# A change to a kernel

A Trainium2 kernel in raw Bass. Each change is traced through the code before it is run; then its result is given, and at the end why.

## The inputs

From the reference program:

~~~python
D_MODEL = 1024
BATCH = 1
SEQ = 512
DEPTH = 1
N_GROUPS = 4
GROUP_WIDTH = D_MODEL // N_GROUPS
HEAD_DIM = 64
GROUP_HEADS = GROUP_WIDTH // HEAD_DIM
CONV_CH = GROUP_WIDTH
CONV_WIDTH = 3
NSA_HEADS = GROUP_HEADS
CMP_LEN = 32
CMP_STRIDE = 16
SLC_LEN = 64
N_SLC = 16
WINDOW = 512
CMP_HIDDEN = GROUP_WIDTH
MLA_HEADS = GROUP_HEADS
Q_LORA = 3 * GROUP_WIDTH // 4
KV_LORA = GROUP_WIDTH // 2
NOPE_DIM = HEAD_DIM
ROPE_DIM = HEAD_DIM // 2
V_DIM = HEAD_DIM
ROPE_THETA = 10000.0
SB_HEADS = GROUP_HEADS
N_BUCKETS = 32
MAX_DISTANCE = 128
D_FF = 4 * D_MODEL
Q_BLOCK = 128
EPS = 1e-6
A_SIZES = [CONV_CH] * 3
NSA_SIZES = [NSA_HEADS * HEAD_DIM] + [HEAD_DIM] * 6 + [3 * NSA_HEADS]
MLA_SIZES = [Q_LORA, KV_LORA, ROPE_DIM]
SB_SIZES = [SB_HEADS * HEAD_DIM] * 3
IN_SIZES = A_SIZES + NSA_SIZES + MLA_SIZES + SB_SIZES
IN_COLS = sum(IN_SIZES)
f32 = jnp.float32
RET_HEADS = 4
RET_DK = 128
RET_DV = 256
RET_CHUNK = 128
GLA_HEADS = 4
GLA_DK = 128
GLA_DV = 256
GLA_RANK = 16
def setup_inputs(seed=0):
    out = dict(first_inputs(seed))
    for name, value in second_inputs(seed + 1).items():
        if name != "x":
            out[name + "_2"] = value
    return out
def setup_inputs(seed=0):
    import zlib
    import numpy as np
    out = dict(_drawn_inputs(seed))
    spreads = {}
    factors = {'conv_b': 3.803,
     'nsa_q_norm': 7.627,
     'nsa_k_norm': 7.966,
     'mla_q_a_norm': 5.567,
     'mla_kv_norm': 3.912,
     'mla_q_norm': 6.123,
     'mla_k_norm': 5.59,
     'norm2_w': 2.71,
     'ret_norm_w_2': 28.0,
     'ret_norm_b_2': 64.0,
     'gla_b_alpha_2': 13.322,
     'gla_norm_w_2': 27.656,
     'attn_sinks_2': 45.512,
     'rel_bias': 3.444,
     'out_norm_w': 3.502,
     'norm_mix_pre_2': 4.314,
     'norm_mix_post_2': 8.0,
     'norm_ffn_pre_2': 7.184,
     'norm_ffn_post_2': 8.0}
    for name, (base, spread) in spreads.items():
        noise = np.random.default_rng([zlib.crc32(name.encode()), seed]).standard_normal(out[name].shape)
        drawn = base * np.exp(spread * noise) if base else spread * noise
        out[name] = __import__('jax').numpy.asarray(drawn.astype(out[name].dtype))
    for name, factor in factors.items():
        out[name] = (out[name] * factor).astype(out[name].dtype)
    return out
~~~

## The kernel

This version passes the check below. Parts that the changes do not touch are left out, as marked.

~~~python
from contextlib import ExitStack
import numpy as np
import concourse.bass as bass
from concourse import mybir
ALU = mybir.AluOpType
ACT = mybir.ActivationFunctionType
F32 = mybir.dt.float32
F32R = mybir.dt.float32r
AX = mybir.AxisListType.X
P = 128
T = 512
N_TAB = 2 * T
NT = T // P
D = 1024
KD = D // P
# ... lines 16 to 49 left out
def plan():
# ... lines 51 to 56 left out
    def together(names, src="h"):
# ... lines 58 to 60 left out
        ends = order[first:]
        del order[first:]
        return (lambda k0, k1: ("fmk", tuple(names), src, k0, k1)), ends
    def quarters(name, src="h"):
        def quarter(k):
            if k == 0:
                held.extend(together([name], src))
            order.append(held[0](k, k + 2))
            if k + 2 == KD:
                order.extend(held[1])
        held = []
        return [lambda k=k: quarter(k) for k in range(0, KD, 2)]
    def tm(name, ns, cols):
        return [lambda s=s: lin((name, "s", s), "tm", 1, name, cols, s, ns) for s in range(ns)]
    def sqs(key, n):
        return [("sq", key, c) for c in range(n)] + [("sq_parts", key)] * (key in IN_PARTS)
    def attention(pairs, lags=(0, 1, 2, 3)):
        n, steps = len(pairs), []
        for i in range(n + lags[-1]):
            for lag, stage in zip(lags, ("att_scores", "att_norm", "att_turn", "att_pv")):
                if 0 <= i - lag < n:
                    steps.append((stage, pairs[i - lag]))
        return steps
    def weave(main, filler):
        n, turned = 0, False
        for i, step in enumerate(main):
            put(step)
            turned |= step[0] == "att_turn"
            if step[0] == "att_pv" and step[1][0][0] in ("slc", "win") and main[i + 1:] and main[i + 1][0] == "att_scores":
                continue
            while n < len(filler) and n * len(main) < (i + 1) * len(filler):
                if turned and not callable(filler[n]) and filler[n][0] == "sb_scores" and step[0] in ("att_scores", "att_norm"):
                    break
                put(filler[n])
                n += 1
        for step in filler[n:]:
            put(step)
    def put(step):
        if callable(step):
            step()
        else:
            order.append(step)
    def F(name, src="h"):
        return lambda: fm(name, src)
    def run(steps):
        for step in steps:
            put(step)
    def down(name, nk, key):
        slots[name] = (sum(n for _, n in slots.values()), KD * nk // 8)
        for o in range(KD):
            order.append(("down", name, nk, o))
            if name in (("down1", LAST1), ("down2", LAST2)):
                steps = [("u", "pre_u", o)] * (key == "pre") + [("sq", key, o)]
                run(reversed(steps) if o == KD - 1 else steps)
                run([("sq_parts", key)] * (o == KD - 1 and key == "pre"))
    for c in range(KD + 3):
        run([("u", "n1", c)] * (c < KD) + [("sq", "n1", c - 3)] * (c >= 3))
    part, ends = together(("kvc", "ksw"))
    run([("fmk", ("kvc",), "h", 0, 4, "hi"), ("fmk", ("ksw",), "h", 0, 4, "hi"),
         ("fmk", ("kvc", "ksw"), "h", 0, 4, "lo"), part(4, KD)])
    def U(kv, s):
        return lambda: lin(("cmp", kv, s), "cmp_up", 1, kv, s)
# ... lines 123 to 130 stand in the diff
         F("sk1"), U(1, 2), U(1, 3), v1[0], v1[1], v1[2], ("cmp_turn_h", 0), v1[3]])
    filler = []
    for h in range(NH):
        lin4 = quarters((("ac", 0), ("au", 0), ("ab", 0), ("ac", 1))[h])
        filler += [("mla_qk", h), ("sq", ("mk", h), 0)] + lin4[:2] + [("sq", ("mq", h), 0), ("mla_rope_q", h),
                   ("norm", ("mk", h))] + lin4[2:] + [("norm", ("mq", h)), ("mla_scale", h)]
    def halves(kind, pair, qt):
        return tuple((kind, 2 * pair + hf, qt) for hf in range(2))
    first = attention([halves(kind, pair, qt) for pair in range(2) for qt in range(NT) for kind in ("slc", "win")])
    run([("cmp_down", 0), ("sq", "kcmp", 0), ("cmp_bias", 0), ("mla_v", 0)] + filler[:3] + [("norm", "kcmp"),
        ("cmp_apply", 0)] + filler[3:9] + [("cmp_scores", 0)] + filler[11:13] + first[0:1] + filler[13:14] + filler[9:10] + first[1:2] +
        filler[14:15] + [("cmp_turn", 0)] + first[2:3] + filler[15:16] + first[3:6] + filler[10:11] + filler[16:17] +
        filler[18:19] + filler[17:18])
    weave(first[6:], filler[19:])
    tiles = [(pair, kt) for pair in range(2) for kt in reversed(range(NT))]
    sbs = []
    for n in range(len(tiles) + 2):
        if n < len(tiles):
            sbs.append(("sb_scores",) + tiles[n])
        if n >= 2 and (n - 2) % NT == NT - 1:
            sbs.append(("sb_pv", tiles[n - 2][0]))
        if 1 <= n <= len(tiles):
            sbs.append(("sb_exp",) + tiles[n - 1])
    cut = len(sbs) - 7
    conv = quarters(("au", 1)) + quarters(("ab", 1))
    mixed = []
    for n in range(4):
        mixed += sbs[n:n + 1] + conv[2 * n:2 * n + 2]
    mixed += sbs[4:5] + sqs(("y", 0), 2) + sbs[5:6] + [("norm", ("y", 0))] + sqs(("y", 1), 2) + sbs[6:7]
    mixed += [("y_out", 0), ("norm", ("y", 1))] + sbs[7:8] + [("y_out", 1)] + sbs[8:cut]
    weave(attention([halves("mla", pair, qt) for pair in range(2) for qt in range(NT)]), mixed)
    order.append(("x_again", 0))
    def wout(cs, k0, k1):
        return ("fmk", tuple(("wout", c) for c in cs), "h", k0, k1)
    _, ends = together([("wout", c) for c in range(4)])
# ... lines 166 to 172 stand in the diff
    part, ends = together([("up1", 0, 0)])
    run([("use_h", "n2"), part(0, KD), ("norm", "n2"), ("st_norm", "n2")] + ends)
    for step in [step for step in order if step[0] == "sb_scores"]:
        at = order.index(step)
        end = order.index(("sb_exp",) + step[1:])
        scores = [n for n in range(at, end) if order[n][0] == "att_scores"]
        norms = [n for n in range(scores[0], end) if order[n][0] == "att_norm"] if scores else []
        order.insert((norms or scores or [at])[0] + 1, ("sb_soft",) + step[1:])
        order.insert(at + 1, ("sb_log",) + step[1:])
    def behind(step, moved):
        for m in moved:
            order.remove(m)
        at = order.index(step) + 1
        order[at:at] = moved
    behind(("sb_scores", 0, 0), [("att_pv", halves("mla", 0, 3)), ("att_turn", halves("mla", 1, 0)), ("sb_log", 0, 0)])
    behind(("sb_log", 1, 3), [("norm", ("y", 1))])
    behind(("sb_scores", 0, 3), [("att_pv", halves("win", 1, 3)), ("sb_log", 0, 3)])
    behind(("att_norm", halves("mla", 1, 1)), [("att_norm", halves("mla", 1, 2))])
    behind(("att_pv", halves("mla", 1, 0)), [("att_scores", halves("mla", 1, 3)), ("y_out", 0)])
    behind(("att_turn", halves("mla", 1, 1)), [("sq", ("y", 1), 0), ("sq", ("y", 1), 1)])
    behind(("sb_exp", 0, 1), [("norm", ("y", 0))])
# ... lines 194 to 199 stand in the diff
            run([("st_" + what, "n2") for what, at in (("sum", 1), ("split", N_ALONE - 1), ("x", N_ALONE - 1)) if c == at])
        for c in range(0, PARTS1[n], 2) if n else ():
            lin(("pair", n, c), "pair", 2)
        down(("down1", n), PARTS1[n], "pre")
        if n < LAST1:
            order.insert(len(order) - 2, ("st_pre", ("pair", n + 1, 0)))
    def branch(b, after_gates=(), whole=lambda name, src="h": [F(name, src)]):
        steps = whole(("gate", b, 0)) + whole(("gate", b, 1)) + list(after_gates)
        for m in range(KD):
            steps += whole(("br", b, m), "o")
            if m + 2 < KD:
                steps += whole(("gate", b, m + 2))
        return steps
    part, ends = together([("rq", 0)])
    run([("use_h", "pre_u"), part(0, KD), ("norm", "pre"), ("apply_h", "pre", "pre")] + ends)
    run([F(("rk", 0)), F(("rq", 1)), ("use_h", "pre")] + tm(("rv", 0), 4, 512))
    for h in range(4):
        run([("ret_scores", h, jt) for jt in range(NT)])
        if h:
            put(("ret_out", h - 1))
        run([F(("rg", h, 0)), ("ret_pv", h), F(("rg", h, 1))])
        if h < 3:
            run(sqs(("ret", h), 2) + ([F(("rq", h + 1))] if h else []) + [F(("rk", h + 1)), ("norm", ("ret", h))])
        if h == 1:
            run(tm(("rv", 1), 4, 512))
    steps = branch(0)
    run(sqs(("ret", 3), 2) + steps[:2] + [("norm", ("ret", 3)), ("ret_out", 3), F("ga"), F(("gq", 0))] +
        steps[2:] + tm(("gv", 0), 4, 512) + [("gla_decay", 0), F(("gk", 0)), ("gla_scale", 0)])
    for h in range(4):
        nxt = (("gq", h + 1), ("gk", h + 1)) if h < 3 else (("gate", 1, 0), ("wq", 0))
        run([F(("gg", h, 0)), F(("gg", h, 1)), ("gla_turn", h), ("gla_states", h)])
        if h < 3:
            put(("gla_decay", h + 1))
        if h:
            put(("gla_split", h - 1))
        run([F(nxt[0]), ("gla_chunks", h)])
        if h == 1:
            run(tm(("gv", 1), 4, 512))
        run(sqs(("gla", h), 2) + [F(nxt[1]), ("norm", ("gla", h))])
        if h < 3:
            put(("gla_scale", h + 1))
        put(("gla_out", h))
    put(("gla_split", 3))
    run([F(("wk", c)) for c in range(2)] + tm("wv", 2, 256))
    filler = branch(1, whole=quarters)[4:]
    for c, at in ((1, 0), (2, 3), (3, 5), (4, 8), (5, 10), (6, 13), (7, 15)):
        filler[4 * at:4 * at] = quarters(("wq", c))
    groups = [(c, g) for c in range(8) for g in range(2)]
    rounds = len(groups) + 2
    for i in range(rounds):
        here = filler[len(filler) * i // rounds:len(filler) * (i + 1) // rounds]
        if i >= 2:
            order.append(("swa_pv",) + groups[i - 2])
        if i < len(groups):
            order.append(("swa_scores",) + groups[i])
        run(here[:1])
        if i < len(groups):
            order.append(("swa_exp",) + groups[i])
        run(here[1:3])
# ... lines 259 to 262 left out
        run(here[3:])
    order.append(("swa_split", 0))
    run(branch(2))
    for c in range(KD - 1):
        run([F(("wout2", c), "m"), ("sq", "post", c)])
    fm(("wout2", KD - 1), "m")
    order[-1] = ("out_end", ("wout2", KD - 1))
    run([("sq", "post", KD - 1), ("norm", "post"), ("res_half", "post", 0, 0), ("res_half", "post", 1, 0),
# ... lines 271 to 273 left out
    for c in range(2, KD):
        run([("residual", "post", c + 1)] * (c + 1 < KD) + [("u", "fpre", c)])
    first, kept, late, freed = ("fg", 0, 0), ("fg", 0, 1), ("fu", 0, 1), ("fu", 0, 0)
    _, ends = together([first, freed, kept, late])
# ... lines 278 to 280 left out
    run(sqs("fpre", KD) + [("use_h", "fpre")] +
        [("fmk", four, "h", k, k + 1, side) for side in ("left", "right") for k in range(2)] +
        [("fmk", (freed, kept, late, first), "h", 2, KD), part(0, KD), third(0, KD), ("norm", "fpre")] +
        ends + end + end_up)
    for n in range(len(PARTS2)):
        for c in range(3, PARTS2[0]) if n == 0 else ():
            fm(("fg", n, c))
            fm(("fu", n, c))
            run([("st_" + what, "fpre") for what in ("norm", "all", "x")] if c == PARTS2[0] - 1 else [])
        for c in range(PARTS2[n]) if n else ():
            lin(("pair2", n, c), "pair", 2)
        down(("down2", n), PARTS2[n], "fpost")
        if n < LAST2:
            order.insert(len(order) - 2, ("st_pre", ("pair2", n + 1, 0)))
    order.append(("norm", "fpost"))
    order.append(("last_add", "fpost"))
    return order, slots
ORDER, SLOTS = plan()
N_SLOTS = sum(n for _, n in SLOTS.values())
WHOLE = [SLOTS[s[1]][0] for s in ORDER if s[0] == "cmp_up"]
EXTRA, FOURTH, LATE = SLOTS[("fg", 0, 0)][0], SLOTS[("wout", 3)][0], SLOTS[("fu", 0, 1)][0]
EARLY = {("wout2", 3): EXTRA, ("wout2", 5): LATE}
SPLIT = [i for i in range(N_SLOTS) if i not in WHOLE and i not in EARLY.values()]
for name, early in EARLY.items():
    SPLIT.insert(SPLIT.index(SLOTS[name][0]), early)
PAIRS = {SLOTS[step[1]][0]: step[1] for step in ORDER if step[0] == "pair"}
PAIR_LIST = list(PAIRS.values())
PHASES = {pre[1]: [p for p in PAIR_LIST if p[:2] == pre[1][:2]] for pre in ORDER if pre[0] == "st_pre"}
PHASE_OF = {p: pre for pre, pairs in PHASES.items() for p in pairs}
PAIRED = {(p[1], p[2] + e) for p in PAIR_LIST if p[0] == "pair" for e in range(2)}
FIRST_PAIR = {p[0]: p for p in reversed(PAIR_LIST)}
RING, BEHIND = {}, {}
def place_weights():
    on, at = [(0, None)] * (2 * SPL), 0
    for n, i in enumerate(SPLIT):
        if i in (EXTRA, FOURTH, LATE) or i - 1 in PAIRS:
            continue
        units = [(PAIRS[i], m) for m in range(7)] if i in PAIRS else [i]
        size = 1 if i in PAIRS else 2
        for m, unit in enumerate(units):
            at = (at + at % size) % (2 * SPL)
            before = max(on[at:at + size], key=lambda x: x[0])[1]
            if before is not None:
                BEHIND[unit] = before
            RING[unit] = at // size
            on[at:at + size] = [(8 * n + m + 1, unit)] * size
            at = (at + size) % (2 * SPL)
place_weights()
RING[EXTRA], RING[FOURTH], RING[LATE] = SPL, SPL + 1, SPL + 2
RAW_AT, RAW_USE, RAW_BEHIND = {}, {}, {}
def place_raw():
    free, users = list(range(RAW)), [[] for _ in range(RAW + 1)]
    for i in SPLIT:
        paired = i in PAIRS or i - 1 in PAIRS
        if paired and RAW not in free:
            free.insert(0, RAW)
        elif not paired and RAW in free:
            free.remove(RAW)
        b = free.pop(0)
        free.append(b)
        if users[b]:
            RAW_BEHIND[i] = users[b][-1]
        users[b].append(i)
        RAW_AT[i], RAW_USE[i] = b, len(users[b])
# ... lines 345 to 351 stand in the diff
    if step[0] in ("tm", "cmp_up") or step[0] == "fm" and step[1] not in TOGETHER:
        LAST_USE[SLOTS[step[1]][0]] = n
    elif step[0] == "fmk" and step[4] == KD:
        for name in step[1]:
            LAST_USE[SLOTS[name][0]] = n
    elif step[0] == "pair":
        LAST_USE.update({(step[1], m): n for m in range(7)})
    elif step[0] == "down":
        for g in range(step[3] * step[2], (step[3] + 1) * step[2]):
            LAST_USE[SLOTS[step[1]][0] + g // 8] = n
ACT_HI = range(SLOTS[("down2", 0)][0] + 3, SLOTS[("pair2", 1, 0)][0])
SOFT_AHEAD, SOFT_LEAD = {}, 6
CONV_AT = {SLOTS[("ab", c)][0] + 2: c for c in range(2)}
LAST_MLA = max(n for n, step in enumerate(ORDER) if step[0] == "att_scores" and step[1][0][0] == "mla")
for n, step in enumerate(ORDER):
    if step[0] == "sb_soft":
        ahead = next(i for i in SPLIT if i in BEHIND and LAST_USE[BEHIND[i]] > n - SOFT_LEAD or
                     i == FOURTH and LAST_MLA > n)
        SOFT_AHEAD.setdefault(ahead, []).append(step[1:])
UNNORMED = ("n1", "n2", "pre_u", "fpre")
FROM_U = (("rq", 0), ("rk", 0), ("rq", 1))
FIRST_LOADS = 2
U_WEIGHT = {"n1": "norm1", "n2": "norm2", "pre_u": "pre", "fpre": "fpre"}
SEMAPHORES = """x_in0 x_in1 x_in2 x_in3 x_back ones_set r_cols mask_in mixer_in kv_in ksw_in kr_in kr_turn kr_again mla_w zeros table_out const_in wqb_in misc_in late_in alibi_in alibi_s bias_in y_out
w_hi wa_hi w_lo slot_used v_chain s_chain sq_s sq_v rstd rstd_used
h_t h_hi hy_hi u_hi h_ready bcast_v gate_v nsa_v sq_hi sq_lo cmpx cmp_s cmp_v att_l att_n att_exp att_p att_tr att_done
lora mla_k mla_q mla_rot sb_sp sb_r sb_lo sb_exp sb_a sb_pe conv_y y_ready p_conv hid_s hid x_ready ret_a ret_done sil
o_ready o_hi m_ready gla_v gla_s gla_kd gla_st gla_a gla_done gla_t prod gate_s merged merged_hl q_s swa_neg swa_m swa_n swa_s swa_p swa_done ft lo_t table last_t last_x last_sum last_f last_r last_c last_l last_y first_hi first_lo
st_h st_t st_xhi st_xlo st_s st_hi st_lo st_pe st_u2 st_q st_c22 hid_p hid_d st_r wq_hi sg prod2 prod_d2 g_right hid_s2 hid_p2""".split()
class Counts:
    def __init__(self, known):
        self.known = known
        self.at = {}
        self.n = {}
        self.sem = {}
    def did(self, name, *key, by=1):
        self.n[name] = self.n.get(name, 0) + by
        assert (name, key) not in self.at, (name, key)
        self.at[(name, key)] = self.n[name]
        return self.sem[name], by
    def after(self, name, *key):
        v = self.at.get((name, key)) or self.known.get((name, key))
        assert v or not self.known, (name, key)
        return self.sem[name], v or 1
def build(nc, a, known):
    ctx = ExitStack()
    with ctx:
        return _program(ctx, nc, a, known)
def _program(ctx, nc, a, known):
    C = Counts(known)
    did, after = C.did, C.after
    for name in SEMAPHORES:
        C.sem[name] = ctx.enter_context(nc.semaphore(name))
    for s in range(RAW + 1):
        C.sem[f"w_landed{s}"] = ctx.enter_context(nc.semaphore(f"w_landed{s}"))
    for s in range(NW):
        C.sem[f"u_landed{s}"] = ctx.enter_context(nc.semaphore(f"u_landed{s}"))
    for b in range(8):
# ... lines 410 to 427 left out
    sq = sb("sq", [P, 2, T])
# ... lines 429 to 435 left out
    r_h = sb("r_h", [P, T])
# ... lines 437 to 461 left out
    def sp_(name, shape, dt=F32):
        return part.enter_context(nc.sbuf_tensor(name, shape, dt))
# ... lines 464 to 467 left out
    cmp_x = sp_("cmp_xt", [P, 2 * 16 * 32])
# ... lines 469 to 581 left out
    def raw(i):
        if RAW_AT[i] == RAW:
            return (w_more if i < SLOTS[("fg", 0, 0)][0] else w_more2)[:]
# ... lines 585 to 603 left out
    KEY_OF = {"pair": "n2", "pair2": "fpre"}
# ... lines 605 to 627 left out
    def gate_free(eng, name):
        n = PAIR_LIST.index(name) - PAIR_LIST.index(FIRST_PAIR["pair2"])
        eng.wait_ge(*gate_low(PAIR_LIST[PAIR_LIST.index(name) - 2]) if n >= 2 else
                    after("hid", "down2", 0, PARTS2[0] - 1))
    def gate_rows(name):
        n = (PAIR_LIST.index(name) - PAIR_LIST.index(FIRST_PAIR["pair2"]) + 1) % 2
# ... lines 634 to 657 left out
    norms = {
        "n1": ([x_sb[:, c] for c in range(KD)], P, T, ones, 1 / D, "eps", [("x", c // 2) for c in range(KD)]),
        "n2": ([x_sb[:, c] for c in range(KD)], P, T, ones, 1 / D, "eps", [ev(("wout", c)) for c in range(KD)]),
# ... lines 661 to 668 left out
        "ksw": ([ks_d], P, T, ones64, 1 / HD, "eps", [ev("ksw")]),
        "nq0": ([nq[:, 0]], P, T, ones64, 1.0, "eps*64", [ev("nq0")]),
        "nq1": ([nq[:, 1]], P, T, ones64, 1.0, "eps*64", [ev("nq1")]),
        "kcmp": ([cmp_k[:, 0, 0:N_CMP]], P, N_CMP, ones64, 1 / HD, "eps", [ev("cmp_k")]),
        "cq": ([cq[:, c] for c in range(2)], P, T, ones, 1 / 192, "eps", [ev("cq0"), ev("cqr")]),
# ... lines 674 to 690 left out
    for step in ORDER:
        if step[0] == "norm":
# ... lines 693 to 697 left out
    for step in ORDER:
        if step[0] == "sq":
# ... lines 700 to 703 left out
    def rstd(key):
# ... lines 705 to 728 left out
    def att(u):
# ... lines 730 to 743 left out
        if kind == "mla":
# ... lines 745 to 770 left out
    def att_row(u):
# ... lines 772 to 774 left out
        return (x_sb if u[0] == "mla" else tmp)[:, r - 4], par[:, NPCOL + 4 * (r - 4):NPCOL + 4 * (r - 4) + 4]
# ... lines 776 to 785 left out
    def _(pe):
# ... lines 787 to 824 left out
        def down_halves(nm, nk, i0):
# ... lines 826 to 846 left out
            def last_square(hf):
                pe.wait_ge(*after("sq_s", "fpost", KD - 1, hf))
                fill(("ms", "fpost", hf), mm(sums[hf], ones[:], sq[:, sq_use[("fpost", KD - 1)] % 2, halves_t[hf]],
# ... lines 850 to 853 left out
        def ms(key, n_src):
# ... lines 855 to 863 left out
            if n_src == 1:
                pe.wait_ge(*after("sq_s", key, 0))
                rhs = sq[0:parts, sq_use[(key, 0)] % 2, 0:cols]
            elif n_src == KD:
# ... lines 868 to 870 left out
                fill(("ms", key), mm(out[:], one[:], sq[:, sq_use[(key, KD - 1)] % 2], False, True))
# ... lines 872 to 889 left out
        seen_h, chunks_seen = "n1", set()
        for step in ORDER:
            stage = step[0]
            if stage == "bias_tables":
# ... lines 894 to 899 left out
            elif stage == "norm" and step[1] not in ("post", "fpost"):
                ms(step[1], len(norms[step[1]][0]))
            elif stage == "out_end":
                name = step[1]
                i = SLOTS[name][0]
# ... lines 905 to 917 left out
                def last_square(hf):
                    pe.wait_ge(*after("sq_s", "post", KD - 1, hf))
                    fill(("ms", "post", hf), mm(sums[hf], ones[:], sq[:, sq_use[("post", KD - 1)] % 2, halves_t[hf]],
# ... lines 921 to 930 left out
            elif stage == "r_cols":
                key = step[1]
                pe.wait_ge(*after("rstd", key))
# ... lines 934 to 941 left out
            elif stage == "y_out":
                seen_h = "y"
            elif stage == "fmk":
                _, names, src, k0, k1, *only = step
                for name in names:
                    if k0 == 0 and only not in (["lo"], ["right"]):
                        slot_ready(SLOTS[name][0])
                        take(name)
                xh, xl = u_of.get(seen_h, lin_src[src]) if src == "h" else lin_src[src]
                if only in (["left"], ["right"]):
                    hf = only == ["right"]
                    side, tail = halves_t[hf], (0,) * (1 - hf)
                    for k in range(k0, k1):
                        wsl = slice(k * P, (k + 1) * P)
                        pe.wait_ge(*after("u_hi", seen_h, k, *tail))
                        for name in names:
                            i = SLOTS[name][0]
# ... lines 959 to 964 left out
                        for name in names:
                            i = SLOTS[name][0]
# ... lines 967 to 971 left out
                for k, some in blocks:
# ... lines 973 to 978 left out
                    for name in some if only != ["lo"] else ():
                        i, loose = SLOTS[name][0], dict(skip_group_check=name in HALVED)
# ... lines 981 to 987 left out
                    if fresh and only != ["hi"]:
                        x_chunk_ready(src, some[0], k)
                        for name in some:
                            i, loose = SLOTS[name][0], dict(skip_group_check=name in HALVED)
# ... lines 992 to 995 left out
            elif stage == "fm" and step[1] not in TOGETHER:
                _, name, src = step
                i = SLOTS[name][0]
# ... lines 999 to 1008 left out
            elif stage == "tm":
                _, slot, name, cols, s, ns = step
                i = SLOTS[slot][0]
# ... lines 1012 to 1070 left out
            elif stage == "down":
                _, name, nk, o = step
                i0 = SLOTS[name][0]
# ... lines 1074 to 1079 left out
                for k in range(nk):
# ... lines 1081 to 1084 left out
                    if o == 0:
                        if name[0] == "down1" and (name[1], k) in PAIRED:
                            pe.wait_ge(*pair_low(name[1], k))
                        elif name[0] == "down2" and name[1]:
                            pe.wait_ge(*gate_low(("pair2", name[1], k)))
# ... lines 1090 to 1100 left out
            elif stage == "cmp_up":
                _, name, kv, s = step
                i = SLOTS[name][0]
# ... lines 1104 to 1109 left out
                for j in range(4):
                    c0 = 512 * kv + 32 * (4 * s + j)
                    last = mm(ps(("cmp_u", kv))[32 * j:32 * j + 32, 0:256], cmp_x[:, c0:c0 + 32],
# ... lines 1113 to 1148 left out
            elif stage == "cmp_scores":
                pe.wait_ge(*after("rstd_used", "kcmp"))
                pe.wait_ge(*after("rstd_used", "nq1"))
# ... lines 1152 to 1168 left out
            elif stage == "att_scores":
                for u in step[1]:
                    if u[0] in ("slc", "win"):
                        pe.wait_ge(*after("rstd_used", "nq1"))
                        pe.wait_ge(C.sem["ksw_in"], 16 * 2)
                    elif u[0] == "mla":
# ... lines 1175 to 1180 left out
            elif stage == "att_turn":
# ... lines 1182 to 1188 left out
            elif stage == "att_pv":
# ... lines 1190 to 1200 left out
                pe.wait_ge(*evacuated({"slc": ("v1", NT - 1), "win": ("v1", NT - 1), "mla": ("mv", 1)}[kind]))
# ... lines 1202 to 1383 left out
    def _(act):
# ... lines 1385 to 1412 left out
        def square(key, c):
# ... lines 1414 to 1429 left out
            act.activation(sq[0:parts, sq_use[(key, c)] % 2, 0:cols], src, ACT.Square)\
               .then_inc(*did("sq_s", key, c))
        def last_half_square(hf):
            act.wait_ge(*after("last_f", hf))
            act.activation(sq[:, sq_use[("fpost", KD - 1)] % 2, halves_t[hf]], ps(last_f + (hf,))[:, 0:T // 2], ACT.Square)\
               .then_inc(*did("sq_s", "fpost", KD - 1, hf))
            act.activation(f_acc[:, KD - 1, halves_t[hf]], ps(last_f + (hf,))[:, 0:T // 2], ACT.Copy).then_inc(*did("last_c", hf))
        def post_square(hf):
            c = KD - 1
            act.wait_ge(*full(("wout2", c, hf)))
            act.activation(sq[:, sq_use[("post", c)] % 2, halves_t[hf]], ps(("wout2", c, hf))[:, 0:T // 2], ACT.Square)\
# ... lines 1441 to 1445 left out
        def post_rstd(hf):
            r_half = rstd("post")[:, halves_t[hf]]
# ... lines 1448 to 1451 left out
            act.activation(r_half, r_half, ACT.Exp, scale=-0.5).then_inc(*did("rstd", "post", hf))
        def norm(key):
# ... lines 1454 to 1463 left out
            if key == "fpost":
                act.wait_ge(*after("rstd_used", ring_order[ring_at[key] - 3]))
                for hf in range(2):
                    r_half = rstd(key)[:, halves_t[hf]]
# ... lines 1468 to 1472 left out
                    act.activation(total, r_half, ACT.Exp, scale=-0.5).then_inc(*did("rstd", key, hf))
# ... lines 1474 to 1477 left out
            if key[0] == "mq":
# ... lines 1479 to 1482 left out
                act.activation(factor, factor, ACT.Exp, scale=-0.5).then_inc(*did("rstd", key))
# ... lines 1484 to 1488 left out
            if key == "n1":
                act.wait_ge(*after("table", "eps"))
            e = EPS_COL[eps]
            act.activation(rstd(key), ps(("ms", key))[0:rows, 0:cols], ACT.Ln, scale=scale,
                           bias=small[0:rows, e, 6:7]).then_inc(*release(("ms", key)))
            act.wait_ge(*evacuated(("ms", key)))
            act.activation(rstd(key), rstd(key), ACT.Exp, scale=-0.5).then_inc(*did("rstd", key))
# ... lines 1496 to 1506 left out
        def raw_hi(name, m):
            b = SLOTS[name][0]
# ... lines 1509 to 1593 left out
        for step in ORDER:
            stage = step[0]
            if stage == "st_norm":
                key = step[1]
                act.wait_ge(*r_bank[key][1])
                act.wait_ge(*after("rstd", key))
# ... lines 1600 to 1625 left out
            if stage == "norm":
                norm(step[1])
# ... lines 1628 to 1631 left out
            elif stage == "bias_tables":
# ... lines 1633 to 1659 left out
            elif stage == "sq":
# ... lines 1661 to 1718 left out
            elif stage == "tm":
# ... lines 1720 to 1726 left out
                for t in range(NT):
                    if name == "v1":
                        if t == 0:
                            act.wait_ge(*evacuated(("r_cols", "n1")))
# ... lines 1731 to 1758 left out
            elif stage == "nsa_apply" and step[1] == "ksw":
                act.wait_ge(*after("rstd_used", "ksw"))
# ... lines 1761 to 1771 left out
            elif stage == "att_scores":
                functions("exp_ln")
                for u in step[1]:
# ... lines 1775 to 1779 left out
                    if "factor" in A:
                        act.wait_ge(*after("rstd", ("mq", u[1])))
# ... lines 1782 to 1785 left out
            elif stage == "att_turn":
# ... lines 1787 to 1912 left out
    def _(dve):
# ... lines 1914 to 1917 left out
        def own(name, *key):
            dve.wait_ge(*after(name, *key))
# ... lines 1920 to 1923 left out
        def squares(key, c):
            srcs, parts, cols, *_ = norms[key]
            if 0 < c < KD - (key not in IN_PARTS):
                own("sq_s", key, c)
                b = [sq[0:parts, sq_use[(key, x)] % 2, 0:cols] for x in (c - 1, c)]
# ... lines 1929 to 1937 left out
        def scaled(key, dst, src, w, parts=P):
            return dve.scalar_tensor_tensor(out=dst, in0=src, scalar=w, in1=rstd(key), op0=ALU.mult, op1=ALU.mult)
# ... lines 1940 to 1949 left out
        def sums(name, which):
            b = SLOTS[name][0]
# ... lines 1952 to 2097 left out
        for step in ORDER:
# ... lines 2099 to 2140 left out
            elif stage == "bias_tables":
# ... lines 2142 to 2144 left out
                    dve.tensor_copy(tab[:, c0:c0 + T], ps(("tab", n))[0:NH, :]).then_inc(*release(("tab", n)))
            elif stage == "sq":
                squares(*step[1:])
                if step[1] == "post" and step[2] < KD - 1:
                    c = step[2]
                    dve.wait_ge(*full(("wout2", c)))
                    own("sq_s", "post", c)
                    dve.tensor_copy(merged[:, c], ps(("wout2", c))[:]).then_inc(*release(("wout2", c)))
            elif stage == "u_half":
                _, key, c, hf = step
                side, tail = halves_t[hf], (0,) * (1 - hf)
                if (c, hf) == (0, 0):
                    h_free(dve, key)
                own("u_hi", key, c, *tail)
                dve.scalar_tensor_tensor(out=u_of[key][1][c][:, side], in0=norms[key][0][c][:, side],
                                         scalar=col(U_WEIGHT[key], c), in1=u_of[key][0][c].bitcast(F32)[:, side],
                                         op0=ALU.mult, op1=ALU.subtract).then_inc(*did("h_ready", key, c, *tail))
            elif stage == "u":
                _, key, c = step
                if c == 0:
                    h_free(dve, key)
                wait_src(dve, norms[key][6][c])
                own("u_hi", key, c)
                dve.scalar_tensor_tensor(out=u_of[key][1][c], in0=norms[key][0][c], scalar=col(U_WEIGHT[key], c),
                                         in1=u_of[key][0][c].bitcast(F32), op0=ALU.mult, op1=ALU.subtract)\
                   .then_inc(*did("h_ready", key, c))
            elif stage == "r_cols":
                key = step[1]
                dve.wait_ge(*full(("r_cols", key)))
                dve.tensor_copy(r_col[:, 0:NT], ps(("r_cols", key))[:, 0:NT]).then_inc(*release(("r_cols", key)))
            elif stage in ("apply_h", "y_out"):
                key = step[1] if stage == "apply_h" else "y"
                if last_h is not None:
                    dve.wait_ge(*full(last_h))
                chunks = range(KD) if stage == "apply_h" else (2 * step[1], 2 * step[1] + 1)
                nk = step[1] if stage == "apply_h" else ("y", step[1])
                def normed(c):
                    src, w = (y[:, c], col("out_norm", c)) if key == "y" else (x_sb[:, c], col(step[2], c))
                    if c - 2 >= chunks[0]:
                        own("h_ready", key, c - 2)
                    event = ("rstd_used", nk) if c == chunks[-1] else ("h_t", key, c)
                    scaled(nk, tmp[:, c % 2], src, w).then_inc(*did(*event))
                    return event
                own("rstd", nk)
                event = normed(chunks[0])
                for c in chunks:
                    t = tmp[:, c % 2]
                    own(*event)
                    if stage == "y_out":
                        dve.tensor_copy(h_hi[:, c], t).then_inc(*did("hy_hi", key, c))
                    if c != chunks[-1]:
                        event = normed(c + 1)
                    own("hy_hi" if stage == "y_out" else "h_hi", key, c)
                    dve.tensor_tensor(h_lo[:, c], t, h_hi[:, c].bitcast(F32), ALU.subtract)\
                       .then_inc(*did("h_ready", key, c))
                own("h_ready", key, chunks[-1])
            elif stage == "fm":
                name, src = step[1], step[2]
                if src == "h":
                    last_h = name
                key = name[0] if isinstance(name, tuple) else name
                if name == "kvc":
                    own("rstd", "n1")
                    dve.wait_ge(*full(name))
                    dve.tensor_tensor(kv_raw[0:HD, 0], ps(name)[0:HD, :], r_h[0:HD], ALU.mult)
                    dve.tensor_tensor(kv_raw[HD:P, 1, 0:T - 1], ps(name)[HD:P, 1:T], r_h[HD:P, 1:T], ALU.mult)
                    dve.tensor_tensor(att_l[HD:P, 0], ps(name)[HD:P, :], r_h[HD:P], ALU.mult).then_inc(*release(name))
                    dve.wait_ge(*evacuated(name))
                elif name in ("ksw", "nq0", "nq1", "cq0", "ckv", "sk0", "sk1"):
                    dst = {"ksw": ks_d, "nq0": nq[:, 0], "nq1": nq[:, 1], "cq0": cq[:, 0], "ckv": ckv[:],
                           "sk0": s_qk[:, 2], "sk1": s_qk[:, 3]}[name]
                    dve.wait_ge(*full(name))
                    dve.tensor_tensor(dst, ps(name)[:], r_h[:], ALU.mult).then_inc(*release(name))
                    dve.wait_ge(*evacuated(name))
                elif name in ("sq0", "sq1"):
                    dve.wait_ge(*full(name))
                    dve.scalar_tensor_tensor(out=s_qk[:, int(name[2])], in0=ps(name)[:], scalar=HD ** -0.5, in1=r_h[:],
                                             op0=ALU.mult, op1=ALU.mult).then_inc(*release(name))
                    dve.wait_ge(*evacuated(name))
                elif name == "cqr":
                    dve.wait_ge(*full(name))
                    own("zeros")
                    dve.tensor_tensor(cq[0:HD, 1], ps(name)[0:HD, :], r_h[0:HD], ALU.mult)
                    dve.tensor_tensor(kr[HD:QKD, 0], ps(name)[HD:QKD, :], r_h[HD:QKD], ALU.mult).then_inc(*release(name))
                    dve.wait_ge(*evacuated(name))
                elif key in ("ac", "au", "ab"):
                    c = name[1]
                    dve.wait_ge(*full(name))
                    v = conv_t[:, 0, 2:2 + T]
                    if key == "ac":
                        if c == 0:
                            chain(dve.memset(conv_t, 0.0))
                        ins = dve.tensor_tensor(conv_t[:, 1, 2:2 + T], ps(name)[:], r_h[:], ALU.mult)
                    elif key == "au":
                        ins = dve.tensor_tensor(v, ps(name)[:], conv_t[:, 1, 2:2 + T], ALU.mult)
                    else:
                        own("conv_y", c)
                        ins = dve.tensor_tensor(y[:, c], ps(name)[:], conv_t[:, 1, 2:2 + T], ALU.mult)
                    ins.then_inc(*release(name))
                    dve.wait_ge(*evacuated(name))
                elif name in FROM_U:
                    dve.wait_ge(*full(name))
                    dve.tensor_tensor((qf if key == "rq" else kf)[:, name[1] % 2], ps(name)[:], rstd("pre"), ALU.mult)\
                       .then_inc(*release(name))
                elif key == "wout":
                    c = name[1]
                    if c == 0:
                        dve.wait_ge(C.sem["x_back"], 16 * 2)
                    dve.wait_ge(*full(name))
                    dve.tensor_tensor(x_sb[:, c], ps(name)[:], x_sb[:, c], ALU.add).then_inc(*release(name))
                elif key == "up1":
                    _, half, c = name
                    n = c
                    if n == 0:
                        own("rstd", "n2")
                    dve.wait_ge(*full(name))
                    dve.scalar_tensor_tensor(out=r1[:, n % 2], in0=ps(name)[:], scalar=0.0, in1=r_h[:], op0=ALU.max,
                                             op1=ALU.mult).then_inc(*release(name))
                    if c:
                        hidden_low(half, c - 1)
                elif key in ("rg", "gg"):
                    _, h, e = name
                    n = sig_at[name]
                    own("gate_s", name)
                    dve.tensor_tensor(silu[:, e], ps(name)[:], sig[:, n % 2], ALU.mult).then_inc(*release(name))
                    dve.wait_ge(*evacuated(name))
                elif key == "br":
                    _, b, m = name
                    n = sig_at[("gate", b, m)]
                    dve.wait_ge(*full(name))
                    dve.wait_ge(*evacuated(("gate", b, m)))
                    t = merged[:, m] if b == 0 else tmp[:, n % 2]
                    ins = dve.tensor_tensor(t, ps(name)[:], sig[:, n % 2], ALU.mult)
# ... lines 2278 to 2283 left out
                elif key == "fg":
                    n = name[2]
                    if n == 0:
                        own("rstd", "fpre")
# ... lines 2288 to 2339 left out
            elif stage == "cmp_x":
# ... lines 2341 to 2346 left out
                t = cmp_x[:, cols].rearrange("p (j n) -> p j n", n=32)
                chain(dve.memset(cmp_x[:, cols], 0.0))
# ... lines 2349 to 2354 left out
            elif stage == "nsa_apply" and step[1] == "ksw":
                own("rstd", "ksw")
                rs = rstd("ksw")
# ... lines 2358 to 2362 left out
                ins.then_inc(*did("rstd_used", "ksw"))
                own("rstd_used", "ksw")
            elif stage == "nsa_apply":
                name = step[1]
                own("rstd", name)
# ... lines 2368 to 2390 left out
            elif stage == "cmp_apply":
                own("rstd", "kcmp")
# ... lines 2393 to 2423 left out
            elif stage == "att_scores":
                for u in step[1]:
# ... lines 2426 to 2435 left out
                    if u == ("mla", 0, 0):
# ... lines 2437 to 2440 left out
                    if "factor" in A:
                        dve.wait_ge(*after("rstd", ("mq", u[1])))
# ... lines 2443 to 2503 left out
            elif stage == "mla_lora":
                own("rstd", "cq")
# ... lines 2506 to 2509 left out
                own("rstd", "ckv")
# ... lines 2511 to 2533 left out
            elif stage == "mla_scale":
                h = step[1]
                own("rstd", ("mk", h))
# ... lines 2537 to 2539 left out
            elif stage == "sb_soft":
# ... lines 2541 to 2561 left out
            elif stage in ("ret_out", "gla_out"):
# ... lines 2563 to 2565 left out
                own("rstd", key)
# ... lines 2567 to 2644 left out
            elif stage == "last_add":
                for hf, chunks in enumerate((range(KD), (0, 1, 4, 2, 5, 3, 6, 7))):
                    side = halves_t[hf]
                    own("rstd", "fpost", hf)
# ... lines 2649 to 2657 left out
            elif stage == "res_half":
                _, key, c, hf = step
                side, tail = halves_t[hf], (0,) * (1 - hf)
                own("rstd", key, hf)
                t = tmp[:, c % 2, side]
                chain(dve.scalar_tensor_tensor(out=t, in0=merged[:, c, side], scalar=col(key, c), in1=rstd(key)[:, side],
# ... lines 2664 to 2666 left out
            elif stage == "residual":
                _, key, c = step
                own("rstd", key, 1)
# ... lines 2670 to 2685 left out
    def _(pool):
# ... lines 2687 to 2710 left out
        def raw_quarter(name, m):
            b = SLOTS[name][0]
# ... lines 2713 to 2735 left out
        for n, i in enumerate(SPLIT):
            if i in PAIRS:
# ... lines 2738 to 2741 left out
                if name[0] == "pair2":
# ... lines 2743 to 2770 left out
            elif i == FOURTH:
                pool.wait_ge(*full(("sc", ("mla", NH - 1, NT - 1))))
            elif i in BEHIND:
                pool.wait_ge(*slot_done[BEHIND[i]])
            if i == SLOTS[("fg", 0, 2)][0]:
# ... lines 2776 to 2783 left out
            size = 256 if n == 0 or i in IN_PIECES else 1024
# ... lines 2785 to 2795 left out
    def _(sp):
# ... lines 2797 to 2816 left out
        for step in loads:
            stage = step[0]
            name = step[1]
            if stage in ("fm", "tm", "cmp_up", "out_end", "pair") or (stage == "down" and step[3] == 0):
                first, count = SLOTS[name]
                early = [EARLY[name]] if name in EARLY else []
                for i in early + [i for i in range(first, first + count) if i not in EARLY.values()]:
# ... lines 2824 to 2841 left out
                    if name == FIRST_PAIR["pair2"]:
# ... lines 2843 to 2845 left out
            if stage == "fm" and name == "cq0":
# ... lines 2847 to 2849 left out
            elif stage == "fm" and name == "cqr":
# ... lines 2851 to 2855 left out
            elif stage == "cmp_up" and name == ("cmp", 1, 1):
                sp.wait_ge(*evacuated("cqr"))
# ... lines 2858 to 2875 left out
        sp.dma_start(a["y"][:, 0:4, left], x_sb[:, 0:4, left]).then_inc(C.sem["y_out"], 16)
        sp.wait_ge(*after("last_sum", 0, 5))
        sp.wait_ge(*after("last_y", KD - 1))
        sp.dma_start(a["y"][:, 4:KD, left], x_sb[:, 4:KD, left]).then_inc(C.sem["y_out"], 16)
        for c in (0, 1, 4, 5, 2, 3, 6, 7):
            sp.wait_ge(*(after("last_x", c) if c < N_PE else
                         after("last_sum", 1, c) if c < KD - 1 else after("x_ready", "fpost", c, 1)))
            sp.dma_start(a["y"][:, c, right], x_sb[:, c, right]).then_inc(C.sem["y_out"], 16)
        sp.wait_ge(C.sem["y_out"], 16 * (KD + 2))
# ... lines 2885 to 2931 left out
def _weights(v):
# ... lines 2933 to 2935 left out
    ab, ac, au, nq, kc, vc, ks, vs, kw, vw, ng, cq, ckv, kr, sq, sk, sv = [
# ... lines 2937 to 2939 left out
    slot = {"kvc": one(np.concatenate([kc, vc], 1)), "ksw": one(np.concatenate([ks, kw], 1)),
            "cq0": one(cq[:, :P]), "cqr": one(np.concatenate([cq[:, P:], kr, zeros(32)], 1)), "ckv": one(ckv)}
    for c in range(2):
        cc = slice(c * P, (c + 1) * P)
        slot.update({f"nq{c}": one(nq[:, cc]), f"sq{c}": one(sq[:, cc]), f"sk{c}": one(sk[:, cc]),
# ... lines 2945 to 2949 left out
    for c, s in enumerate(_fm(v["w_out"][0])):
        slot[("wout", c)] = s
    for half in range(len(PARTS1)):
        first = sum(PARTS1[:half]) * P
        for c in range(PARTS1[half]):
            slot[("up1", half, c)] = one(v["ffn_w1"][0][:, first + c * P:first + (c + 1) * P])
            if ("pair", half, c - 1) in SLOTS:
# ... lines 2957 to 2961 left out
    rq, rk, rv, rg, gq, gk, gv, gg, ga, sq, sk, sv, gate = [w2[:, at[i]:at[i + 1]] for i in range(len(sizes))]
# ... lines 2963 to 2973 left out
    sq = sq.reshape(D, 16, HD)[:, pairs].reshape(D, 1024)
    for c in range(8):
        slot[("wq", c)] = one(sq[:, c * P:(c + 1) * P])
# ... lines 2977 to 2989 left out
    for n in range(len(PARTS2)):
        first = sum(PARTS2[:n]) * P
        for c in range(PARTS2[n]):
# ... lines 2993 to 2995 left out
            slot[("pair2", n, c)] = np.stack([slot[("fu", n, c)], slot[("fg", n, c)]])
# ... lines 2997 to 3001 left out
    return np.concatenate([of(name, n) for name, (_, n) in SLOTS.items()])
# ... lines 3003 to 3054 left out
~~~

## The check

Each version is built for the chip and then run in the instruction-level simulator with its race detector on. The run must end, and the outputs must be finite and agree with the reference within bounds. A version can fail by a data race, a semaphore race, a deadlock, NaN or inf, wrong values, a read of memory that it has not written, or a refusal by the build. The simulator fills memory that was never written with NaN and refuses most reads of bytes that still belong to an earlier tile.

## Change 1, to the kernel above

~~~diff
--- before.py
+++ after.py
@@ -123,8 +123,8 @@
     v1 = tm("v1", 4, 396)
     nq0 = quarters("nq0")
     cqr, sq0 = quarters("cqr"), quarters("sq0")
-    run(nq0[:1] + [("norm", "n1")] + ends + nq0[1:] + [("sq", "ksw", 0), ("cmp_x", 0), ("cmp_x", 1), ("bias_tables", 0), ("norm", "ksw"),
-         ("nsa_apply", "ksw"), F("nq1"), ("sq", "nq0", 0), F("cq0"), ("sq", "nq1", 0), U(0, 0), U(0, 1)] + cqr[:2] +
+    run(nq0[:1] + [("norm", "n1")] + ends[::-1] + nq0[1:] + [("sq", "ksw", 0), ("bias_tables", 0), ("norm", "ksw"),
+         ("nsa_apply", "ksw"), ("cmp_x", 0), ("cmp_x", 1), F("nq1"), ("sq", "nq0", 0), F("cq0"), ("sq", "nq1", 0), U(0, 0), U(0, 1)] + cqr[:2] +
         [("norm", "nq0"), ("nsa_apply", "nq0")] + cqr[2:] + [("norm", "nq1"), ("nsa_apply", "nq1"), ("sq", "cq", 0),
          ("sq", "cq", 1), ("sq_parts", "cq"), F("ckv"), U(0, 2), U(0, 3)] + sq0[:1] + [("norm", "cq"), ("sq", "ckv", 0)] + sq0[1:] +
         [("norm", "ckv"), ("mla_lora", 0), F("sq1"), ("mla_rope_k", 0), U(1, 0), U(1, 1), F("sk0"), ("r_cols", "n1"),
@@ -166,7 +166,7 @@
     run(sbs[cut:cut + 1] + sqs(("y", 2), 2) + sbs[cut + 1:cut + 2] + [wout((0,), 0, 2)] + sbs[cut + 2:cut + 3] + [("norm", ("y", 2))] +
         sbs[cut + 3:cut + 4] + [("y_out", 2), wout((0,), 2, 4)] + sbs[cut + 4:-2])
     run([wout((1, 2), 0, 3), sbs[-2], wout((1, 2), 3, 4), wout((3,), 0, 1), sbs[-1], ("x_again", 1)] + sqs(("y", 3), 2) +
-        [wout((3,), 1, 4), ("norm", ("y", 3)), wout((0, 1, 2), 4, 6), wout((3,), 4, 6), ("y_out", 3), wout((0, 1, 2), 6, KD)])
+        [wout((3,), 1, 4), wout((0,), 4, 5), ("norm", ("y", 3)), wout((0,), 5, 6), wout((1, 2), 4, 6), wout((3,), 4, 6), ("y_out", 3), wout((0, 1, 2), 6, KD)])
     for c in range(KD):
         run([wout((3,), 6, KD)] * (c == 3) + (ends[c:c + 1] or [F(("wout", c))]))
         run([("u", "n2", c), ("sq", "n2", c)] if c < KD - 1 else [("sq", "n2", c), ("u", "n2", c), ("sq_parts", "n2")])
@@ -194,6 +194,10 @@
     behind(("att_norm", halves("mla", 1, 3)), [("y_out", 0)])
     behind(("att_scores", halves("mla", 1, 3)), [("sq", ("y", 1), 0), ("sq", ("y", 1), 1)])
     behind(("sb_exp", 0, 0), [("norm", ("y", 1))])
+    behind(("sb_soft", 1, 3), [("y_out", 0)])
+    behind(("sb_soft", 1, 2), [("y_out", 1)])
+    behind(wout((0,), 2, 4), [("norm", ("y", 2)), ("y_out", 2)])
+    behind(("att_turn", halves("mla", 0, 3)), [("sq", ("y", 0), 0)])
     for n in range(len(PARTS1)):
         for c in range(1, N_ALONE) if n == 0 else ():
             fm(("up1", n, c))
@@ -345,7 +349,7 @@
 place_raw()
 NW = 3
 TOGETHER = {name for step in ORDER if step[0] == "fmk" for name in step[1]}
-IN_PIECES = range(SLOTS["cqr"][0], SLOTS[("pair2", 1, 0)][0])
+IN_PIECES = set(range(SLOTS["cqr"][0], SLOTS[("pair2", 1, 0)][0])) - {SLOTS[("wout", 4)][0]}
 HALVED = {name for step in ORDER if step[0] == "fmk" and step[-1] == "left" for name in step[1]}
 LAST_USE = {}
 for n, step in enumerate(ORDER):
~~~

### Trace

1. The hunks.
 - Hunk 1: `ends[::-1]` swaps the closing `fm` steps of `together(("kvc", "ksw"))`. It touches `ks_d`, `kv_raw`, `att_l`, `r_h` and two PSUM banks. `cmp_x` 0 and 1 move behind `nsa_apply ksw`.
 - Hunk 2: `wout((0, 1, 2), 4, 6)` becomes `wout((0,), 4, 5)` before `norm (y,3)`, then `wout((0,), 5, 6)` and `wout((1, 2), 4, 6)`.
 - Hunk 3: four `behind` calls move `y_out` 0, 1 and 2, `norm (y,2)` and `sq (y,0) 0`.
 - Hunk 4: `IN_PIECES` becomes a set without the slot of `("wout", 4)`, which alters the pool's `size` from 256 to 1024 there.

2. Hunk 1, new order after the chunk loop: `fmk` pieces of kvc/ksw, the first quarter of nq0, `norm n1`, `fm ksw`, `fm kvc`, the remaining nq0 quarters, `sq ksw`. Lines 58 to 60 are left out, but `ends = order[first:]` with names ("kvc", "ksw") and the name "ends" point to one `fm` per name in that order, so ksw now leads.

3. VectorE at `fm ksw`: `dve.wait_ge(*full(name))`, then `dve.tensor_tensor(dst, ps(name)[:], r_h[:], ALU.mult)` with `dst = ks_d`. What orders `r_h`? Its writer is ScalarE in `norm("n1")`: `act.activation(rstd(key), ps(("ms", key))..., ACT.Ln ...)` and then `act.activation(rstd(key), rstd(key), ACT.Exp, scale=-0.5).then_inc(*did("rstd", key))`. That `r_h` is the destination for n1 follows from the kvc branch, which does `own("rstd", "n1")` immediately before multiplying by `r_h[0:HD]`.

4. Which wait did ksw rely on before? The kvc branch ran first on the same engine, and its `own("rstd", "n1")` held the queue. The ksw branch shares its code with nq0, cq0, ckv and sk0, and none of these waits for rstd. With the swap, the wait comes after the ksw multiply.

5. Could `full("ksw")` carry the order? The PE finishes ksw in `part(4, KD)`, before the nq0 quarter and before `ms("n1", KD)`. ScalarE needs the result of `ms` to begin Ln. The ksw completion therefore precedes the sum of squares on the PE and implies nothing about Ln or Exp; in practice the multiply can start well before `r_h` exists.

6. Could an earlier VectorE wait carry it? The preceding printed VectorE work is `u n1 c` (waits on `u_hi` and the source) and `squares`, which waits on `sq_s`. Those ScalarE squares all come before the norm. Lines 2099 to 2140 of the VectorE loop are left out, so a norm handler there cannot be inspected; however, the explicit `own("rstd", "n1")` in the kvc branch, and likewise `own("rstd", "n2")` at the first up1, shows the design of putting the wait at the first consumer. The suspicion stands: ScalarE writes and VectorE reads `r_h` with nothing between them, and engines synchronise only through semaphores, as the Trainium skill states under "The Big Picture".

7. The kvc side after the swap: it waits for rstd and its own bank, then writes `kv_raw` and `att_l`. `cmp_x` now follows `nsa_apply ksw` and still follows kvc on VectorE. `nsa_apply ksw` has `own("rstd", "ksw")` for its statistic. That move brings no new hazard in the printed lines.

8. Hunk 2: chunk k = 4 is made by `y_out` 2 (chunks 4, 5), which is placed behind `wout((0,), 2, 4)` by hunk 3. `wout((0,), 4, 5)` comes later, so the producer precedes it in every queue. Bank 0 accumulates k = 4, then 5, then 6 to 8; `take(name)` runs only at `k0 == 0`. `norm (y,3)` does not read the wout banks. Coverage for outputs 1, 2 and 3 is still 4 to 6. Closed.

9. Hunk 3: `norm (y,2)` is inserted before `y_out` 2 by list order. `sb_soft` (1,3) precedes `sb_soft` (1,2), so `y_out` 0 precedes `y_out` 1, and `norm (y,1)` sits behind `sb_exp (0,0)`, earlier than `sb_scores (1,2)`. The target of `sq (y,0) 0` against its partner chunk depends on the weave and on unprinted lines; it is left open.

10. Hunk 4: the pool takes one 1024-wide piece for `("wout", 4)`. The pool's loop tests `i in IN_PIECES`, and a set answers that as a range does. The waits on that piece are in lines left out, so the matter stays there.

11. Ranking: the `r_h` read in step 3 is first in time, in the first attention projections, and is independent of schedule length. ScalarE's later write conflicts with the unordered read, which the race detector should report; stale or unwritten contents (NaN) would be a consequence of the same fault. The forecast is a data race on `r_h`, with the unseen VectorE lines as the residual doubt.

Verdict before the run: it fails with a data race (chance of passing: 14 in 100).

### Result

The version read memory that it had not written, or went out of bounds.

~~~text
RuntimeError: Attempt to read data for sbuf tensor r_h (id: 24) accessed memory that's uninitialized
~~~

## Trying a fix

Steps 3 to 5 of the trace found this: `r_h` in the message is the tensor that the `ksw` multiply reads before `rstd` of `n1` has been signalled. The repair has to put that wait ahead of the new first reader; the `ksw` branch keeps the swapped order.

~~~diff
--- before.py
+++ after.py
@@ -2216,4 +2216,6 @@
                     dve.wait_ge(*evacuated(name))
                 elif name in ("ksw", "nq0", "nq1", "cq0", "ckv", "sk0", "sk1"):
+                    if name == "ksw":
+                        own("rstd", "n1")
                     dst = {"ksw": ks_d, "nq0": nq[:, 0], "nq1": nq[:, 1], "cq0": cq[:, 0], "ckv": ckv[:],
                            "sk0": s_qk[:, 2], "sk1": s_qk[:, 3]}[name]
~~~

VectorE now holds the `ksw` multiply until ScalarE's Exp for `n1` has completed, and every later reader of `r_h` follows in the same queue. The wait adds no increment, and its producer needs neither the `ksw` nor the `kvc` evacuation as far as the printed lines show, so no cycle is expected. The larger risk is a second fault among the `y_out`, `norm` and `sq` moves or the 1024-wide piece, which the early stop hid. Chance of passing: 77 in 100.

The patched version passed the check.

The run confirms that the wait before the `ksw` multiply removes the fault and shows none behind it, though it was not run on a chip. The patch cures and gives up no part of the change; no hunk was tested alone. The wait left in `kvc` is now redundant. The forecast's "every later reader of `r_h` follows in the same queue" is too wide: at `r_cols`, PE makes its own `pe.wait_ge(*after("rstd", key))`.

## Why change 1 failed

The deciding rule is in the code and in the Trainium skill's big picture: engines synchronise only through semaphores, so the first VectorE reader of a ScalarE result needs the wait, and later readers in VectorE's queue inherit it. Before the change kvc came first, and its `own("rstd", "n1")` covered ksw. On a chip the unpatched read would also be unordered, so ksw could be scaled by stale bytes; not run.

The trace in hindsight. Steps 3 to 6 reached the right lines; the wrong step is 11, which forecasts a data race and says "stale or unwritten contents (NaN) would be a consequence of the same fault". It assumed, unchecked, that the race report comes first. Step 5 had the facts against that: PE finishes ksw before `ms("n1", KD)`, so the multiply is likely to run before Ln has written anything. `r_h = sb("r_h", [P, T])` is a separate tensor, and no printed step fills it earlier. With the check refusing reads of unwritten memory, that refusal was the better forecast.

Step 9 left the place of `sq (y,0) 0` open, and step 10 the effect of `IN_PIECES`; neither was named a fault, and the patched version keeps both and passed in the simulator.

To carry over. When a change reorders steps on one engine, find the semaphore wait that only the formerly first consumer makes, and check that the new first consumer is ordered after the producer too, by that wait or by another. If the unguarded operand has had no earlier write and the read is likely to run before its first write, expect this checker to report an uninitialized read rather than a race.
